# A change to a kernel

A Trainium2 kernel in raw Bass. Each change is traced through the code before it is run; then its result is given, and at the end why.

## The inputs

From the reference program:

~~~python
D_MODEL = 1024
BATCH = 1
SEQ = 256
DEPTH = 2
GRID_W = 64
CTX_LEN = 256
N_EVEN = (DEPTH + 1) // 2
N_ODD = DEPTH // 2
D_FF = 4 * D_MODEL
NORM_EPS = 1e-6
NEG_INF = -1e30
FNET_GROUPS = 8
FNET_GROUP_W = 64
FNET_W = FNET_GROUPS * FNET_GROUP_W
SSD_HEAD_DIM = 64
SSD_HEADS = 24
SSD_GROUPS = 4
SSD_HPG = SSD_HEADS // SSD_GROUPS
SSD_STATE = 128
SSD_INNER = SSD_HEADS * SSD_HEAD_DIM
SSD_CONV_DIM = SSD_INNER + 2 * SSD_GROUPS * SSD_STATE
SSD_CONV_W = 5
SSD_CHUNK = 128
EVEN_IN = FNET_W + SSD_INNER + SSD_CONV_DIM + 2 * SSD_HEADS
EVEN_MIX = FNET_W + SSD_INNER
HEAD_DIM = 64
WIN_Q_HEADS = 8
WIN_KV_HEADS = 2
WIN_GQA = WIN_Q_HEADS // WIN_KV_HEADS
WIN_RADIUS = 128
WIN_BLOCK = 128
NA_HEADS = 8
NA_ROWS = 8
NA_COLS = 16
ODD_IN = (WIN_Q_HEADS + 2 * WIN_KV_HEADS) * HEAD_DIM + 3 * NA_HEADS * HEAD_DIM
ODD_MIX = (WIN_Q_HEADS + NA_HEADS) * HEAD_DIM
ROPE_THETA = 10000.0
kernel_name = "hybrid_fourier_ssd_window_na_prefix_trunk"
~~~

The reference program's inputs, by name, type and shape:

~~~text
x: float32 [1, 256, 1024]
c: float32 [1, 1024]
ctx: float32 [1, 256, 1024]
c_ctx: float32 [1024]
w_mod: float32 [2, 1024, 6144]
b_mod: float32 [2, 6144]
norm_mix_g: float32 [2, 1024]
norm_ff_g: float32 [2, 1024]
w_ff1: float32 [2, 1024, 4096]
w_ff2: float32 [2, 4096, 1024]
w_in_even: float32 [1, 1024, 4656]
conv_w: float32 [1, 5, 2560]
conv_b: float32 [1, 2560]
dt_bias: float32 [1, 2, 24]
a_log: float32 [1, 2, 24]
d_skip: float32 [1, 24]
ssd_norm_g: float32 [1, 1536]
w_out_even: float32 [1, 2048, 1024]
w_in_odd: float32 [1, 1024, 2304]
q_norm_win: float32 [1, 64]
k_norm_win: float32 [1, 64]
sink_win: float32 [1, 8]
q_norm_na: float32 [1, 64]
k_norm_na: float32 [1, 64]
rpb_na: float32 [1, 8, 15, 31]
w_out_odd: float32 [1, 1024, 1024]
~~~

## The kernel

This version passes the check below. Parts that the changes do not touch are left out, as marked.

~~~python
import math
from contextlib import ExitStack
import concourse.bass as bass
from concourse import mybir
import numpy as np
ALU = mybir.AluOpType
ACT = mybir.ActivationFunctionType
AX = mybir.AxisListType.X
F32 = mybir.dt.float32
F32R = mybir.dt.float32r
P = 128
D = 1024
SEQ = 256
CTX = 256
T = SEQ + CTX
NCH = T // P
KT = D // P
NMOD = 6 * KT
D_FF = 4 * D
EPS = 1e-6
NEG = -1e30
GRID_W = 64
FN_W = 512
FN_T = FN_W // P
G = 4
R = 6
HD = 64
GX = R * HD
XT = GX // P
NS = 128
NH = G * R
INNER = NH * HD
COL_Z = FN_W
COL_X = COL_Z + INNER
COL_B = COL_X + INNER
COL_C = COL_B + G * NS
COL_DT = COL_C + G * NS
CONV_T = (INNER + 2 * G * NS) // P
CONV_W = 5
PADW = SEQ + CONV_W - 1
RING = 4
BASE = 16512
AHEAD = 2
LEAD = 3
FF_CHUNKS = D_FF // D
QUADS = 4
MG0 = 3
MI0 = NMOD // (MG0 * QUADS)
NR0 = MG0 + 1
MU0 = NR0 * KT
MR0 = 3
MRH = 2 * MR0
HT = KT // 2
MG1 = FF_CHUNKS
MI1 = NMOD // (MG1 * QUADS)
MR1 = 4
MOD_WITH = (0, 1, 2, 4, 5, 7, 9, 11, 13, 14)
MOD_AFTER = (0, 2, 4, 5, 7, 8, 10, 11)
MOD_ROW, MOD_COL, MOD_ADD = 14, 15, 15
B_GEMM = (0, 1)
B_TR = 2
B_AUX = (3, 7)
B_SEG = 4
B_Y = 6
B_TOK = (4, 5, 6, 7)
X_BANKS = (3, 5, 6, 0, 1)
SCAN_F = (2, 3, 0, 1)
SCAN_B = (3, 2, 1, 0)
STATES = [("f", 2), ("b", 3), ("f", 3), ("b", 2), ("f", 0), ("b", 1)]
NQ = 16
NKH = 10
ODD_AT = {"qn": (768, SEQ), "kn": (1280, T), "qw": (0, SEQ), "kw": (512, T)}
ODD = [(kind, int(i), ODD_AT[kind][0] + P * int(i), ODD_AT[kind][1]) if kind != "v" else ("v", int(i), 640 if i == "0" else 1664 + P * int(i), T)
       for kind, i in (q.split(".") for q in ("v.0 kw.0 kn.0 kn.1 v.1 qw.0 qw.1 v.2 qw.2 qw.3 kn.2 qn.0 qn.1 kn.3 qn.2 qn.3 v.3 v.4").split())]
NORM_FF0, NORM_MIX1, NORM_FF1 = ("norm", 0, "ff"), ("norm", 1, "mix"), ("norm", 1, "ff")
LEADS = [NORM_FF0, NORM_MIX1, NORM_FF1]
LEAD_BANKS = (4, 5)
HOISTED = 3
HI_ON_ACT = (0, 1, 2, 4, 6)
MOD_AFTER_LEAD = (3, 4, 6, 7, 8, 9, 10, 11)
# ... lines 81 to 89 left out
    dftw = np.zeros((P, 2 * P))
# ... lines 91 to 95 left out
    dfts = np.zeros((P, 2, SEQ))
# ... lines 97 to 126 left out
ATTN = [(t, qt) for t in range(8) for qt in range(2)]
NORM0 = ("norm", 0, "mix")
PICK_W = 64
C0_A = 4 * P + PICK_W
C0_W = 6 * P + 2 * P + 2 * SEQ + PICK_W
EVEN_W = SEQ // 2 + 1
C1_W = 2 * SEQ + 4 * P + 2 * P
def script():
    s = [("vecs",)]
    pending, due = [], []
    def unit_done():
        for d in due:
            d[0] -= 1
        while due and due[0][0] <= 0:
            s.append(due.pop(0)[1])
    def mods(g, k):
        s.append(("mu", g, k))
        unit_done()
        if k == KT - 1:
            due.extend([[1, ("mrow", g)], [2, ("mcol", g)]])
    s.append(("xsq",))
    s += [("xin", f) for f in range(HT)]
    s += [("mu", 0, k) for k in (0, 1)] + [("xnt", f) for f in (0, 1)]
    s += [("mu", 0, k) for k in (2, 3, 4)] + [("xnt", f) for f in (2, 3)]
    s += [("mu", 0, k) for k in (5, 6, 7)] + [("wload", u) for u in range(2)]
    s += [("mrow", 0), ("xnt", 4), ("xnt", 5), ("mcol", 0), ("wsplit", 0), NORM0, ("xnt", 6), ("xnt", 7), ("xin", HT)]
    s += [("mu", 1, 0), ("mu", 1, 1), ("early", 0), ("mu", 1, 2), ("mu", 1, 3), ("early", 1), ("mu", 1, 4), ("mu", 1, 5),
          ("mu", 1, 6), ("mu", 1, 7), ("wload", 2), ("prime",), ("mrow", 1), ("early", 2), ("mcol", 1), ("early", 3), ("half",)]
    s += [("xin", f) for f in range(HT + 1, KT)]
    def gemm(kind, i):
        for t in pending:
            s.append(("silu" if ("taps", t) in s else "taps", t))
        s.append(("gemm", kind, i))
        pending[:] = [t for t in pending if ("silu", t) not in s]
        unit_done()
        if kind == "conv":
            pending.append(i)
    rest = [(j, k) for j in range(2, NR0) for k in range(KT)]
    dft = {2: [("dtraw",)], 3: [("dtcol",)], 4: [("dtcum",)], 5: [("arow",)], 6: [("dftw", 0)], 7: [("dfts", 0), ("dftw", 1)], 8: [("dfts", 1), ("dftw", 2)]}
    for n, (kind, t) in enumerate([("conv", t) for t in conv_tiles(0)] + [("fn", t) for t in range(FN_T)]):
        gemm(kind, t)
        for g, k in rest[MOD_WITH[n]:MOD_WITH[n + 1]]:
            mods(g, k)
        s.extend(dft.get(n, []))
    for g, k in rest[MOD_WITH[9]:]:
        mods(g, k)
    s += [("silu", t) for t in pending if ("taps", t) in s]
    pending[:] = [t for t in pending if ("silu", t) not in s]
    s += [("dfts", 2), ("dftw", 3), ("dfts", 3)]
    for g in range(G):
        zs = [("z", XT * g + i) for i in range(XT)]
        if g < G - 1:
            convs = [("conv", t) for t in conv_tiles(g + 1)]
            slots = convs + [None] * (5 - len(convs)) + zs
        else:
            slots = zs + [None] + [("outA", m) for m in range(4)]
        def slot(n):
            if slots[n]:
                gemm(*slots[n])
        def states(i, n):
            for d, ch in STATES[i:i + n]:
                s.append(("state", g, d, ch))
        def mixsplits(half, *tiles):
            if g == G - 1:
                s.extend(("mixsplit", half, f) for f in tiles)
        ch = SCAN_F
        if g == 0:
            s += [("toks", g, c_) for c_ in ch]
            s.append(("cb", g))
            s.append(("seg", g, "f", ch[0]))
        slot(0)
        states(0, 3)
        if g:
            s.append(("ysum", g - 1))
        states(3, 3)
        s.append(("seg", g, "b", ch[0]))
        mixsplits(0, 0)
        last = g == G - 1
        if last:
            s.extend(("xskip", g, i) for i in range(XT))
            s.append(("seg", g, "f", ch[1]))
        slot(1)
        if not last:
            s.extend(("xskip", g, i) for i in range(XT))
        if g:
            s.append(("ynorm", g - 1))
# ... lines 213 to 285 left out
def mlp_plan(layer, after=MOD_AFTER):
    g = [("ff1", m) for m in range(KT)] + [("ff2", m) for m in range(KT)]
    plan = []
    for n, q in enumerate(g):
        plan.append(q)
        if layer == 0 and n in after:
            plan.append(("mod", after.index(n)))
    return plan
def conv_tiles(g):
    return [12 + g, 16 + g] + [XT * g + i for i in range(XT)]
def trunk(nc, x, ctx, w_mod, vectors, w_ff1, w_ff2, w_in_even, w_dt, w_out_even, w_in_odd, rpb_na, w_out_odd,
          consts0, consts1, out):
    steps = script()
    def tile_of(w, t):
        return w[bass.ds(t, 1)].rearrange("t p k n -> (t p) k n")
    def mod_rows(layer, k, col, width):
        return w_mod[layer][P * k:P * k + P, bass.ds(col, width)]
    def source(kind, i):
        if kind == "fn":
            return tile_of(w_in_even, i)
        if kind == "z":
            return tile_of(w_in_even, COL_Z // P + i)
        if kind == "conv":
            return tile_of(w_in_even, COL_X // P + i)
        if kind in ("outA", "outB"):
            return tile_of(w_out_even, KT * (kind == "outB") + i)
        if kind == "outO":
            return tile_of(w_out_odd, i)
        return tile_of(w_in_odd, {o[:2]: o[2] for o in ODD}[(kind, i)] // P)
# ... lines 315 to 321 left out
    def job(key, bank, freed=None, filled=None, n=1):
        if not filled:
            in_full[bank] += n
        if not freed:
            in_free[bank] += n
        jobs[key] = (bank, in_full[bank] - n + 1)
        filled_by[key] = filled or (f"full{bank}", jobs[key][1])
        freed_by[key] = freed or (f"free{bank}", in_free[bank])
        free_before[key] = last.get(bank)
        last[bank] = freed_by[key]
    for st in steps:
# ... lines 333 to 370 left out
        elif k == "mlp":
# ... lines 372 to 376 left out
            if st[1] == 0:
                job(st + ("mrow",), B_AUX[1], filled=("mfull_done", MG1), freed=("row_done", NR0 + MG1))
                job(st + ("mcol",), B_TR, filled=("mcol_done", NR0 + MG1), freed=("modc_done", NR0 + MG1))
            consumed += [None] * (FF_CHUNKS * 2 * KT - 4) + [(f"full{b}", in_full[b] - i) for i in (1, 0) for b in B_GEMM]
# ... lines 381 to 389 left out
        elif k == "lead":
            j = LEADS.index(st[1])
            job(st, B_Y, filled=("shift_done", j + 1), freed=("cvec_done", j + 1))
            if st[1] != NORM_MIX1:
                for i, b in enumerate(B_GEMM):
                    job(st + (i,), LEAD_BANKS[i], filled=(f"full{b}", in_full[b] + 1), freed=("zr_done", 2 * j + i + 1))
        elif k == "norm":
            n_sq += 1
            n_var += 1
            job(st, B_AUX[0], freed=("var_done", n_var))
        elif k == "dtraw":
            job(st, B_AUX[0], freed=("dtrow_done", 1))
        elif k == "dtcol":
            job(st, B_AUX[0], freed=("dtv_done", 1))
        elif k == "arow":
            job(st, B_AUX[0], freed=("arow_done", 1))
        elif k == "dtcum":
            job(st, B_AUX[0], freed=("dtx_done", 2))
            job(st + ("tot",), B_AUX[0], freed=("dtx_done", 3))
        elif k == "dftw":
            for q in range(2):
                job(st + (q,), (B_AUX[0], B_Y)[q], freed=("vf_done", 2 * st[1] + q + 1))
        elif k == "dfts":
            n_mix += 1
            job(st, B_TR, freed=("mix_done", n_mix))
        elif k == "toks":
            job(st, (B_TR, B_Y)[nk % 2], freed=("xdt_done", nk))
        elif k == "ynorm":
            n_mix += XT
        elif k == "vtok":
            job(st, B_TR, freed=("vtok_done", nk))
        elif k == "ysum":
            n_var += 1
            job(st, B_TR, freed=("var_done", n_var))
        elif k == "state":
            job(st, (B_AUX + (B_Y,))[(nk - 1) % 3], freed=("ent_done", nk))
        elif k == "cb":
            job(st, B_AUX[0])
        elif k == "hstat":
            job(st, B_AUX[n_aux % 2], freed=("hv_done", nk))
            n_aux += 1
        elif k == "yoff":
            for i, (q, none) in enumerate((("f", SCAN_F[0]), ("b", SCAN_B[0]))):
                if st[2] != none:
                    job(st + (q,), B_SEG + i)
        elif k == "y":
            job(st, (B_Y, B_TR)[(nk - 1) % 2])
        elif k == "rot":
            job(st, B_Y)
        elif k == "dup":
            job(st, B_TR, freed=("kd_done", st[1] + 1))
# ... lines 441 to 457 left out
    with ExitStack() as stack:
        at = [BASE]
        assert BASE % 256 == 128
        def place(name, shape, dt=F32, offset=None):
            size = 4 * int(np.prod(shape[1:]))
            if offset is None:
                grain = 256 if size >= 1024 else 64
                at[0] += (at[0] % 64 and 64 - at[0] % 64) + (grain == 256) * ((BASE - at[0]) % 256 // 64 * 64)
                offset = at[0]
                at[0] += size
            assert offset + size <= 229344, (name, offset, size)
            return nc.alloc_sbuf_tensor_at(name, shape, dt, offset=offset)
# ... lines 470 to 536 left out
        wdt = place("wdt", [P, KT, 2 * NH], offset=o)
# ... lines 538 to 540 left out
        arow = place("arow", [2 * NH, T], offset=o + 6912)
# ... lines 542 to 569 left out
        dftw = c0[:, C0_A + 2 * P:C0_A + 4 * P]
        dfts = c0[:, C0_A + 4 * P:C0_W].rearrange("p (k l) -> p k l", k=2)
# ... lines 572 to 589 left out
        rows = nc.dram_tensor("acum_rows", (2 * G, NCH, R, P), F32, kind="Internal").ap()
        ps = stack.enter_context(nc.psum_tensor("ps", [P, 8, 512], F32))
        sem = lambda n: stack.enter_context(nc.semaphore(n))
# ... lines 593 to 606 left out
        S = {n: sem(n) for n in names}
# ... lines 608 to 615 left out
        def signalled(what):
            return S[what] if what in S else (bank_full if what[:4] == "full" else bank_free)[int(what[-1])]
        def filled(key):
            what, n = filled_by[key]
            return signalled(what), n
        def emptied(key):
            what, n = free_before[key]
            return signalled(what), n
        def filling(key):
            return bank_full[jobs[key][0]]
        def ledger():
            counts, last_result = {}, []
            def signal(s_):
                counts[s_] = counts.get(s_, 0) + 1
                last_result[:] = [s_, counts[s_]]
                return s_
            def freeing(key):
                what, n = freed_by[key]
                last_result[:] = [signalled(what), n]
                return signalled(what)
            def latest():
                return tuple(last_result)
            return signal, freeing, latest, counts
        def operands(st):
            if st[1] in ("outA", "outB"):
                half = int(st[1] == "outB")
                return mix_hi[half], mix_lo[half]
            return a_hi, a_lo
        odd_tokens = {o[:2]: o[3] for o in ODD}
        def tokens(st):
            return odd_tokens.get(st[1:], SEQ if st[1] == "outO" else T)
# ... lines 647 to 678 left out
        def step_used(st, f):
            if f < KT - 1:
                return pair_used, (KT - 1) * LEADS.index(st) + f + 1
            return lead_full[st][1]
        reader = {("norm", 0, "ff"): ("gemm", "outA", KT - 1),
                  ("norm", 1, "mix"): ("mlp", 0), "attn": ("gemm", "v", 4), ("norm", 1, "ff"): ("gemm", "outO", KT - 1)}
        def readers(st):
            r = reader.get(st)
            if r and r[0] == "mlp":
                return [(bank_full[b], jobs[r + (b,)][1] - 1 + FF_CHUNKS * KT) for b in B_GEMM]
            return [filled(r)] if r else []
        def entering(d, ch):
            i = scans[d].index(ch) - 1
            return None if i < 0 else i
        def y_jobs(g, ch):
            return [q for q in [("y", g, ch), ("yoff", g, ch, "f"), ("yoff", g, ch, "b")] if q in jobs]
        def st_S(i, par):
            return ("S", i, par)
        def exponential_done(i, par):
            if ATTN[i][0] < 4:
                return exp_done, i + 1
            what, n = freed_by[st_S(i, par)]
            return signalled(what), n
        def decay_tile(c):
            return eys[3] if c == 14 else eys[c % 3]
        def head_col(st):
            return NH * dirs[st[2]] + R * st[1]
        def rms_of(st):
            if st[0] == "norm":
                return None
            return nt[:, qk_n[st[1:]] % 2, 0:odd_tokens[st[1:]]]
        def ktile(kind, i):
            if kind[0] == "q":
                return qT[:, i + 4 * (kind == "qn"), :]
            return kT[:, i + (kind == "kn"), :]
        def slot_free(u):
            what, n = consumed[u - RING]
            return signalled(what), n
        def loop_slot_free(st, n):
            k, back = (n - RING, 0) if n >= RING else (n - RING + 2 * KT, 1)
            b, first = jobs[st + (B_GEMM[k % 2],)]
            return bank_full[b], first + k // 2 - back * KT, KT
        def moving_rows(w_, u, half):
            return w_[:, u % RING, 4 * half:4 * half + 4, :].rearrange("p k n -> p (k n)")
# ... lines 723 to 725 left out
        def _(sp):
            def load(u, src):
                if u >= RING:
                    sp.wait_ge(*slot_free(u))
                sp.dma_start(raw[:, u % RING, :, :], src).then_inc(raw_in[u % RING], 16)
            def fetch(n):
                j, kk = n // KT, n % KT
                if j < 2:
                    if n >= MRH:
                        sp.wait_ge(mu_used, n - MRH + 1)
                    src = mod_rows(0, kk, 0, 2 * D).rearrange("p (a c) -> p a c", a=2)[:, :, 4 * P * j:4 * P * j + 4 * P]
                    sp.dma_start(mhalf[:, n % MRH, :, :], src).then_inc(modh_in[n % MRH], 16)
                    return
                m = n - 2 * KT
                sp.wait_ge(mu_used, n - MR0 + 1 if m >= MR0 else 2 * KT)
                sp.dma_start(mring[:, m % MR0, :], mod_rows(0, kk, QUADS * MI0 * P * (j - 1), QUADS * MI0 * P)).then_inc(mod_in[m % MR0], 16)
            def fetch_rows(c):
                g, ch = seg_l[2 * c][1], seg_l[2 * c][3]
                for di in range(2):
                    sp.dma_start(decay_tile(c)[:, di, :, :], rows[G * di + g, ch:ch + 1, :, :].broadcast_to([P, R, P])).then_inc(rows_in[c % 3][di], 16)
            for st in steps:
                if st == ("arow",):
                    sp.wait_ge(arow_done, 1)
                    for dg in range(2 * G):
                        sp.dma_start(rows[dg].rearrange("c r l -> r c l"), arow[R * dg:R * dg + R, :].rearrange("r (c l) -> r c l", c=NCH)).then_inc(rows_out, 16)
                elif st == ("dftw", 0):
                    sp.wait_ge(rows_out, 16 * 2 * G)
                    fetch_rows(0)
                elif st == ("dfts", FN_T - 1):
                    sp.wait_ge(*filled(st))
                    fetch_rows(1)
                    sp.wait_ge(mu_used, MU0)
                    fetch_rows(2)
                elif st[0] == "y" and y_n[st] + 3 < NCH * G and y_n[st] + 3 != 14:
                    sp.wait_ge(*filled(st))
                    fetch_rows(y_n[st] + 3)
                elif st == ("ygate", G - 2):
                    sp.wait_ge(*filled(("y", G - 2, SCAN_F[-1])))
                    sp.wait_ge(gated, G - 1)
                    fetch_rows(14)
                if st[0] == "mu":
                    _, j, kk = st
                    n = KT * j + kk
                    if j < 2:
                        fetch(n)
                    elif n + MR0 < MU0:
                        fetch(n + MR0)
                elif st == ("xsq",):
                    for t in range(NCH):
                        src = (x, ctx)[t // 2][0, P * (t % 2):P * (t % 2) + P, :]
                        sp.dma_start(xload[:, t, :], src).then_inc(x_in[t], 16)
                elif st == ("prime",):
                    sp.dma_start(wdt[:, :, :], w_dt).then_inc(wdt_in, 16)
                    sp.dma_start(c0[:, C0_A:C0_W], consts0[:, C0_A:C0_W]).then_inc(dft_in, 16)
                elif st[0] in ("wload", "gemm"):
# ... lines 781 to 793 left out
                elif st == ("mlp", 1):
                    u0 = unit[st]
                    j0 = [jobs[st + (b,)][1] for b in B_GEMM]
                    def fetch(cc, n, first):
                        k, back = (n - RING) % (2 * KT), int(n < RING)
                        if first and back:
                            sp.wait_ge(*slot_free(u0 + n))
                        elif k < KT:
                            sp.wait_ge(bank_full[B_GEMM[k % 2]], j0[k % 2] + k // 2 - back * (KT // 2) + cc * (KT // 2))
                        else:
                            sp.wait_ge(unit_done, k - KT + 1 - back * KT + cc * KT)
                        src = tile_of((w_ff1, w_ff2)[n >= KT], cc * KT + (FF_CHUNKS * KT + n % KT))
                        sp.dma_start(raw[:, (u0 + n) % RING, :, :], src).then_inc(raw_in[(u0 + n) % RING], 16)
# ... lines 807 to 811 left out
                elif st[0] == "mlp":
                    L = st[1]
# ... lines 814 to 833 left out
            for q in range(4):
                t, c_ = q // 2, 512 * (q % 2)
                sp.wait_ge(fin_done, q + 1)
                sp.dma_start(out[0, P * t:P * t + P, c_:c_ + 512], fin[:, t, c_:c_ + 512]).then_inc(out_in, 16)
            sp.wait_ge(out_in, 64)
        @block.gpsimd
        def _(pool):
# ... lines 841 to 848 left out
            for st in steps:
# ... lines 850 to 864 left out
                elif st[0] == "state":
                    _, g, d, ch = st
                    n, di = st_n[st], dirs[d]
                    pool.wait_ge(xdt_done, tok_n[("toks", g, ch)] + 1)
                    pool.wait_ge(dtx_done, 3)
                    if n >= 4:
                        pool.wait_ge(*filled(st_l[n - 4]))
                    if n % 4 >= 2 and g:
                        pool.wait_ge(*filled(("y", g - 1, SCAN_F[-1])))
                    pool.tensor_tensor(heads(xws[n % 4]), heads(xdt[:, di, ch, :]),
                                       dts["dte"][:, ch, NH * di + R * g:NH * di + R * g + R].unsqueeze(2).broadcast_to([P, R, HD]),
                                       ALU.mult).then_inc(xw_done, 1)
        @block.scalar
        def _(act):
            signal, freeing, latest, counts = ledger()
            def high(u, passes=0):
                act.wait_ge(raw_in[u % RING], 16 * (u // RING + 1) + passes)
                nc.scalar.activation(w_hi[:, u % RING, :, :], raw[:, u % RING, :, :], ACT.Copy).then_inc(hi_done, 1)
            def shift_high(st):
                L, sh = st[1], shift_of[st]
                act.wait_ge(modc_done, mods_ready[st])
                nc.scalar.activation(shp[:, :, 0:2], mod[:, L, sh:sh + KT, :], ACT.Copy).then_inc(signal(shh_done), 1)
            def plain_high(st, f):
# ... lines 888 to 906 left out
                act.wait_ge(*latest())
                nc.scalar.activation(a_hi[:, f, c_:c_ + ntok], u32[:, f % 2, 0:ntok], ACT.Copy).then_inc(signal(vhi_done), 1)
            act.dma_start(vec[:, :, :], vectors).then_inc(vec_in, 16)
            act.dma_start(c0[:, 0:C0_A], consts0[:, 0:C0_A]).then_inc(c0_in, 16)
            for st in steps:
# ... lines 912 to 960 left out
                        if f >= 2:
                            act.wait_ge(split_done, split_at[st] + f - 1)
                        else:
                            act.wait_ge(vsplit_done, KT * j + KT - 1 + f)
                        for i in range(ntok // SEQ):
                            last_half = i == ntok // SEQ - 1
                            nc.scalar.activation(u32[:, f % 2, SEQ * i:SEQ * i + SEQ], nt[:, f % 2, SEQ * i:SEQ * i + SEQ], ACT.Identity,
                                                 bias=mod[:, st[1], shift_of[st] + f, i:i + 1], scale=coefA[:, f, i:i + 1]).then_inc(signal(uo_done if last_half else act_seq), 1)
                        if f in HI_ON_ACT:
                            act.wait_ge(*latest())
                            if st != NORM_FF1:
                                act.wait_ge(*step_used(st, f))
                            nc.scalar.activation(a_hi[:, f, 0:ntok], u32[:, f % 2, 0:ntok], ACT.Copy).then_inc(signal(ahi_done), 1)
                        if f == 1 and st != NORM_FF1:
                            act.wait_ge(*filled(("lead", st)))
                            nc.scalar.activation(crow[0:4, :], ps[0:4, jobs[("lead", st)][0], 0:2 * P], ACT.Copy).then_inc(signal(crow_done), 1)
                        if f == (KT - 1 if st == NORM_FF1 else 4):
                            high(u0 + 4)
                elif k == "dtraw":
                    act.wait_ge(wdt_in, 16)
                    nc.scalar.activation(wdt_hi[:, :, :], wdt[:, :, :], ACT.Copy).then_inc(signal(wdthi_done), 1)
                elif k == "dtcol":
                    act.wait_ge(dtv_done, 1)
                    nc.scalar.activation(dts["t2"][:, :, :], dts["tmp"][:, :, :], ACT.Abs).then_inc(signal(act_seq), 1)
                    act.wait_ge(*latest())
                    nc.scalar.activation(dts["t3"][:, :, :], dts["t2"][:, :, :], ACT.Exp, scale=-1.0).then_inc(signal(dte_done), 1)
                    act.wait_ge(*latest())
                    nc.scalar.activation(dts["ea"][:, :, :], dts["t3"][:, :, :], ACT.Ln, bias=1.0).then_inc(signal(dtln_done), 1)
                elif k == "dfts":
                    b = jobs[st][0]
                    act.wait_ge(*filled(st))
                    if st[1]:
                        act.wait_ge(mix_done, st[1])
                    nc.scalar.activation(sines, ps[:, b, :].rearrange("p (s t) -> p s t", s=2)[:, :, EVEN_W:SEQ], ACT.Copy).then_inc(signal(sines_done), 1)
                elif k == "arow":
                    b = jobs[st][0]
                    act.wait_ge(*filled(st))
                    nc.scalar.activation(arow[:, :], ps[0:2 * NH, b, :], ACT.Copy).then_inc(signal(arow_done), 1)
                elif k == "dtcum":
                    b = jobs[st][0]
                    act.wait_ge(*filled(st))
                    nc.scalar.activation(acum[:, :, :], ps[:, b, 0:192].rearrange("p (c h) -> p c h", c=NCH), ACT.Copy).then_inc(signal(act_seq), 1)
                    nc.scalar.activation(dts["ea"][:, :, :], ps[:, b, 0:192].rearrange("p (c h) -> p c h", c=NCH), ACT.Exp).then_inc(signal(dtx_done), 1)
                    nc.scalar.activation(dts["dte"][:, :, :], ps[:, b, 192:384].rearrange("p (c h) -> p c h", c=NCH), ACT.Exp).then_inc(signal(dtx_done), 1)
                    b = jobs[st + ("tot",)][0]
                    act.wait_ge(*filled(st + ("tot",)))
                    nc.scalar.activation(dts["tot"][:, :, :], ps[:, b, 0:192].rearrange("p (c h) -> p c h", c=NCH), ACT.Exp).then_inc(signal(dtx_done), 1)
                elif k == "xin":
                    b = jobs[st][0]
# ... lines 1010 to 1081 left out
                elif k == "xskip":
                    _, g, i = st
                    act.wait_ge(xbc_done, 5 * g + 3 + i)
                    if g == G - 1:
                        act.wait_ge(*filled(("y", g - 1, SCAN_F[-1])))
                    nc.scalar.activation(mixF[:, FN_T + XT * g + i, :], xbc[:, g % 2, 2 + i, :], ACT.Copy,
                                         scale=dsk[:, XT * g + i:XT * g + i + 1]).then_inc(signal(xskip_done), 1)
# ... lines 1089 to 1092 left out
                elif k == "seg":
                    n, di = seg_n[st], dirs[st[2]]
                    ey = decay_tile(n // 2)
                    if n == 0:
                        act.wait_ge(dtx_done, 3)
                    act.wait_ge(rows_in[n // 2 % 3][di], 16 * (n // 6 + 1))
                    for r in range(R):
# ... lines 1100 to 1103 left out
                elif k == "ygate":
                    g = st[1]
                    act.wait_ge(gated, g + 1)
                    nc.scalar.activation(gate[:, :, :], mixF[:, FN_T + XT * g:FN_T + XT * g + XT, :], ACT.Square).then_inc(signal(ysq_done), 1)
                elif k == "ysum":
                    b = jobs[st][0]
# ... lines 1110 to 1166 left out
                elif k == "mlp":
                    L = st[1]
# ... lines 1169 to 1171 left out
                    def one_pass(cc, first, last):
                        n = 0
                        for kind, m in plan:
# ... lines 1175 to 1194 left out
                            if n == MOD_ROW:
                                act.wait_ge(mcol_done, NR0 + cc)
                                act.wait_ge(mfull_done, 1 + cc)
                                nc.scalar.activation(mrow[:, 0:MI1 * P], ps[:, B_AUX[1], 0:MI1 * P], ACT.Copy).then_inc(row_done, 1)
                            n += 1
                    one_pass(0, True, False)
# ... lines 1201 to 1229 left out
        def _(dve):
            v = nc.vector
            signal, freeing, latest, counts = ledger()
            def low(u, passes=0):
                dve.wait_ge(hi_done, u + 1 + passes)
                v.tensor_tensor(w_lo[:, u % RING, :, :], raw[:, u % RING, :, :], w_hi[:, u % RING, :, :].bitcast(F32),
                                ALU.subtract).then_inc(lo_done, 1)
            def gating(st):
                n, i, b = z_n[st], st[2] % XT, jobs[st][0]
                dve.wait_ge(zt_done, n + 1)
                if i == 0 and n:
                    dve.wait_ge(*filled(("ysum", st[2] // XT - 1)))
                v.scalar_tensor_tensor(out=gate[:, i, :], in0=zt[:, :], scalar=1.0, in1=ps[:, b, :],
                                           op0=ALU.add, op1=ALU.mult).then_inc(signal(gate_done), 1)
            def residual(st, key, m, L, gate_tile):
                b = jobs[key][0]
                dve.wait_ge(*filled(key))
                halves = tokens(st) // SEQ
                for i in range(halves):
                    hs = hT[:, m, SEQ * i:SEQ * i + SEQ]
                    v.scalar_tensor_tensor(out=hs, in0=ps[:, b, SEQ * i:SEQ * i + SEQ],
                                               scalar=mod[:, L, gate_tile, i:i + 1], in1=hs, op0=ALU.mult, op1=ALU.add).then_inc(signal(h_done if i == halves - 1 else dve_seq), 1)
# ... lines 1252 to 1264 left out
            def plain_low(st, f):
                j, ntok, c_ = LEADS.index(st), width_of[st], first_col[st]
                dve.wait_ge(vhi_done, KT * j + f + 1)
                v.tensor_tensor(a_lo[:, f, c_:c_ + ntok], u32[:, f % 2, 0:ntok], a_hi[:, f, c_:c_ + ntok].bitcast(F32), ALU.subtract).then_inc(vsplit_done, 1)
            v.memset(coefA[:, 0, 0:1], 0.0).then_inc(signal(hid_done), 1)
            v.memset(coefA[:, 0, 1:2], 0.0).then_inc(signal(hid_done), 1)
            for st in steps:
# ... lines 1272 to 1346 left out
                    def scaled(f):
                        if KT * j + f >= 2:
                            dve.wait_ge(uo_done, KT * j + f - 1)
                        v.tensor_tensor(nt[:, f % 2, 0:ntok], hT[:, f, 0:ntok], rms, ALU.mult).then_inc(signal(nt_done), 1)
# ... lines 1351 to 1363 left out
                            dve.wait_ge(*latest())
                        v.tensor_tensor(a_lo[:, f, 0:ntok], u32[:, f % 2, 0:ntok], a_hi[:, f, 0:ntok].bitcast(F32), ALU.subtract).then_inc(signal(split_done), 1)
                        if f + 2 < KT:
                            scaled(f + 2)
                        if f == (KT - 1 if st == NORM_FF1 else 4):
                            dve.wait_ge(ccol_done, j + 1)
                            v.tensor_copy(cvec[:, :, :], ps[:, jobs[("lead", st)][0], 2 * P:2 * P + 4].rearrange("p (t s) -> p t s", t=2)).then_inc(cvec_done, 1)
                            for i in range(2):
                                dve.wait_ge(*lead_full[st][i])
                                if st == NORM_MIX1:
                                    to = vT[:, :] if ODD[i][0] == "v" else ktile(*ODD[i][:2])
                                else:
                                    to = hr[:, i, 0:ntok]
                                    if st == NORM_FF1:
                                        dve.wait_ge(hq_done, FF_CHUNKS * KT)
                                v.tensor_tensor(to, ps[:, LEAD_BANKS[i], 0:ntok], rms, ALU.mult).then_inc(zr_done, 1)
                        if f == (KT - 1 if st == NORM_FF1 else 5):
                            low(u0 + 4)
                elif k == "dtraw":
                    dve.wait_ge(wdthi_done, 1)
                    v.tensor_tensor(wdt_lo[:, :, :], wdt[:, :, :], wdt_hi[:, :, :].bitcast(F32), ALU.subtract).then_inc(signal(wdtlo_done), 1)
                    b = jobs[st][0]
                    dve.wait_ge(*filled(st))
                    v.tensor_copy(dtrow[:, :], ps[0:2 * NH, b, :]).then_inc(signal(dtrow_done), 1)
                elif k == "dtcol":
                    b = jobs[st][0]
                    dve.wait_ge(*filled(st))
                    v.tensor_tensor(dts["tmp"][:, :, :], ps[:, b, 0:192].rearrange("p (c h) -> p c h", c=NCH),
                                             bc[:, None, 48:96].broadcast_to([P, NCH, 48]), ALU.add).then_inc(signal(dtv_done), 1)
                    dve.wait_ge(dte_done, 1)
                    v.tensor_scalar(dts["dt"][:, :, :], dts["t3"][:, :, :], 1.0, None, ALU.add).then_inc(signal(dve_seq), 1)
                    dve.wait_ge(*latest())
                    v.tensor_scalar(dts["dt"][:, :, :], dts["dt"][:, :, :], -1.0, None, ALU.add).then_inc(signal(dve_seq), 1)
                    dve.wait_ge(*latest())
                    v.tensor_tensor(dts["dt"][:, :, :], dts["t3"][:, :, :], dts["dt"][:, :, :], ALU.subtract).then_inc(signal(dve_seq), 1)
                    dve.wait_ge(dtln_done, 1)
                    dve.wait_ge(*latest())
                    v.tensor_tensor(dts["dt"][:, :, :], dts["dt"][:, :, :], dts["ea"][:, :, :], ALU.add).then_inc(signal(dve_seq), 1)
                    dve.wait_ge(*latest())
                    v.scalar_tensor_tensor(out=dts["dt"][:, :, :], in0=dts["tmp"][:, :, :], scalar=0.0, in1=dts["dt"][:, :, :],
# ... lines 1404 to 1406 left out
                elif k == "gemm":
# ... lines 1408 to 1410 left out
                    if st[1] == "fn":
                        dve.wait_ge(*filled(st))
                        if st[2] >= 2:
                            dve.wait_ge(*filled(("dftw", st[2] - 2, 1)))
                        v.tensor_copy(uf[:, st[2] % 2, :], ps[:, b, :]).then_inc(signal(uf_done), 1)
                    elif st[1] == "z":
# ... lines 1417 to 1445 left out
                elif k == "dftw":
                    if st[1]:
                        dve.wait_ge(*filled(("dfts", st[1] - 1)))
                    for q in range(2):
                        b = jobs[st + (q,)][0]
# ... lines 1451 to 1462 left out
                elif k == "toks":
                    _, g, ch = st
                    if ch == SCAN_F[0]:
                        if g == 0:
                            dve.wait_ge(*filled(("dfts", FN_T - 1)))
                        else:
                            for q in y_jobs(g - 1, SCAN_F[-1]):
# ... lines 1470 to 1476 left out
                elif k == "state":
# ... lines 1478 to 1485 left out
                    if st_n[st] % len(STATES) == 0:
                        dve.wait_ge(dtx_done, 3)
                    if old is None:
                        v.tensor_copy(hent[:, di, new, :], ps[:, b, 0:GX]).then_inc(signal(ent_done), 1)
                    else:
                        v.tensor_tensor(heads(hent[:, di, new, :]), heads(hent[:, di, old, :]),
                                            dts["tot"][:, ch, NH * di + R * g:NH * di + R * g + R].unsqueeze(2).broadcast_to([P, R, HD]), ALU.mult).then_inc(signal(dve_seq), 1)
                        dve.wait_ge(*latest())
                        v.tensor_tensor(hent[:, di, new, :], hent[:, di, new, :], ps[:, b, 0:GX], ALU.add).then_inc(signal(ent_done), 1)
# ... lines 1495 to 1559 left out
                    def one_pass(cc, first, last):
                        for n in range(2 * KT):
                            if not (last and n >= 2 * KT - AHEAD) and not (first and n < HOISTED):
                                low(u0 + n + AHEAD, cc * (2 * KT))
                            if n < KT:
                                dve.wait_ge(hq_done, h0 + n + 1 + cc * KT)
                                v.tensor_copy(b_hi[:, n, 0:SEQ], hq[:, n % 2, 0:SEQ]).then_inc(hidhi_done, 1)
                                dve.wait_ge(hidhi_done, h0 + n + 1 + cc * KT)
                                v.tensor_tensor(b_lo[:, n, 0:SEQ], hq[:, n % 2, 0:SEQ], b_hi[:, n, 0:SEQ].bitcast(F32),
                                                ALU.subtract).then_inc(hid_done, 1)
# ... lines 1570 to 1573 left out
                elif k == "mlp":
                    L = st[1]
# ... lines 1576 to 1630 left out
                elif k == "hnorm":
# ... lines 1632 to 1637 left out
                    if qk_n[st[1:]]:
                        dve.wait_ge(qn_done, qk_n[st[1:]])
                    v.tensor_tensor(c_, r_, r_, ALU.mult).then_inc(signal(dve_seq), 1)
                    dve.wait_ge(*latest())
                    v.scalar_tensor_tensor(out=c_, in0=ps[:, b, 0:odd_tokens[st[1:]]], scalar=HD * EPS, in1=c_, op0=ALU.add, op1=ALU.mult).then_inc(signal(hv_done), 1)
                    v.scalar_tensor_tensor(out=x_, in0=x_, scalar=vt[:, 2, g_q[st[1]]:g_q[st[1]] + 1],
                                           in1=r_, op0=ALU.mult, op1=ALU.mult).then_inc(signal(dve_seq), 1)
                    dve.wait_ge(hv_done, qk_n[st[1:]] + 1)
                    v.tensor_scalar(c_, c_, -0.5 / HD, 1.5, ALU.mult, ALU.add).then_inc(signal(dve_seq), 1)
                    dve.wait_ge(*latest())
                    v.tensor_tensor(x_, x_, c_, ALU.mult).then_inc(signal(qn_done), 1)
                elif k == "rot":
                    x_ = ktile(*st[1:])[:, 0:SEQ]
# ... lines 1651 to 1709 left out
                elif k == "out":
                    dve.wait_ge(grow_done, 2)
                    dve.wait_ge(htok_done, 4)
                    for q in range(4):
                        t, c_ = q // 2, 512 * (q % 2)
                        dve.wait_ge(*filled(("acc", q)))
                        v.tensor_tensor(nt[:, q % 2, :], ps[:, B_TOK[q], :], grow[:, c_:c_ + 512], ALU.mult).then_inc(signal(dve_seq), 1)
                        dve.wait_ge(*latest())
                        v.tensor_tensor(fin[:, t, c_:c_ + 512], nt[:, q % 2, :], fin[:, t, c_:c_ + 512], ALU.add).then_inc(signal(fin_done), 1)
        @block.tensor
        def _(pe):
            mm = nc.tensor.matmul
            def product(out_ap, n, hi, lo, ntok, ready=None):
                for k in range(KT):
                    if ready:
                        pe.wait_ge(ready[0], ready[1] + k)
                    for j, (w_, x_) in enumerate(((w_hi, hi), (w_hi, lo), (w_lo, hi))):
                        ins = mm(out_ap, w_[:, n % RING, k, :], (x_[k][:, 0:ntok] if type(x_) is list else x_[:, k, 0:ntok]), start=(k == 0 and j == 0), stop=(k == KT - 1 and j == 2))
                return ins
            def pair_product(outs, tiles_, hi, lo, ntok, ready, second_waits, ks=range(KT)):
                def part(i, k):
                    for j, (w_, x_) in enumerate(((w_hi, hi), (w_hi, lo), (w_lo, hi))):
                        ins = mm(outs[i], w_[:, tiles_[i] % RING, k, :], (x_[k][:, 0:ntok] if type(x_) is list else x_[:, k, 0:ntok]), start=(k == 0 and j == 0), stop=(k == KT - 1 and j == 2))
                    return ins
# ... lines 1734 to 1742 left out
            def row_product(b, unit_, kk, width):
                for q in range(QUADS):
                    ins = mm(ps[32 * q:32 * q + 32, b, 0:width], sil32[:, kk, :], unit_[:, width * q:width * q + width],
                             start=(kk == 0), stop=(kk == KT - 1), skip_group_check=True)
                return ins
            def columns(b, n):
                for i in range(n):
                    ins = mm(ps[:, b, 2 * QUADS * i:2 * QUADS * i + 2 * QUADS], mrow[:, P * i:P * i + P], pick, start=True, stop=True)
                return ins
            n_sq = 0
            for st in steps:
# ... lines 1754 to 1807 left out
                    def part(i, kk):
                        for q, (w_, x_) in enumerate(((w_hi, a_hi), (w_hi, a_lo), (w_lo, a_hi))):
                            ins = mm(ps[:, LEAD_BANKS[i], 0:ntok], w_[:, slot + i, kk, :], x_[:, kk, c_:c_ + ntok], start=(kk == 0 and q == 0), stop=(kk == KT - 1 and q == 2))
                        return ins
# ... lines 1812 to 1860 left out
                elif k == "dtcum":
# ... lines 1862 to 1872 left out
                    if free_before[st + ("tot",)]:
                        pe.wait_ge(*emptied(st + ("tot",)))
                    mm(ps[:, b, 0:192], ones, dts["dta"][:, :, :].rearrange("p c h -> p (c h)"), start=True, stop=True).then_inc(filling(st + ("tot",)), 1)
                elif k == "early" or (k == "gemm" and st in starts):
                    ks = range(KT)
# ... lines 1878 to 1950 left out
                elif k == "arow":
                    pe.wait_ge(dtx_done, 3)
                    b = jobs[st][0]
                    if free_before[st]:
# ... lines 1955 to 2004 left out
                elif st == ("mlp", 1):
                    u0, h0 = unit[st], FF_CHUNKS * KT
                    def quarter(q, u, m, begin, end):
                        t, half = q // 2, q % 2
                        for j, (x_, w_) in enumerate(((b_hi, w_hi), (b_hi, w_lo), (b_lo, w_hi))):
                            ins = mm(ps[:, B_TOK[q], :], x_[:, m, P * t:P * t + P], moving_rows(w_, u, half), start=(begin and j == 0), stop=(end and j == 2))
                        return ins
                    def rows_of_h():
                        pe.wait_ge(h_done, mlp_h[1])
                        for q in range(4):
                            t, half = q // 2, q % 2
                            key = ("htok", q)
                            b = jobs[key][0]
                            if free_before[key]:
                                pe.wait_ge(*emptied(key))
                            for i in range(4):
                                ins = nc.tensor.transpose(ps[:, b, P * i:P * i + P], hT[:, 4 * half + i, P * t:P * t + P], ident)
                            ins.then_inc(filling(key), 1)
                    def one_pass(cc, first, last):
# ... lines 2024 to 2038 left out
                        for m in range(KT - 2 if last else KT):
# ... lines 2040 to 2044 left out
                            for q in range(4):
                                ins = quarter(q, u, m, first and m == 0, False)
                            ins.then_inc(unit_done, 1)
                        if last:
                            for q in range(4):
# ... lines 2050 to 2059 left out
                elif k == "mlp":
                    L = st[1]
# ... lines 2062 to 2186 left out
_INS = ["x", "ctx", "w_mod", "vectors", "w_ff1", "w_ff2", "w_in_even", "w_dt", "w_out_even", "w_in_odd", "rpb_na", "w_out_odd"]
def vectors(inputs):
    get = lambda name: np.asarray(inputs[name])
    out = np.zeros((P, 4, P), np.float32)
    cols = [get("b_mod").reshape(-1, P), get("norm_mix_g").reshape(-1, P), get("norm_ff_g").reshape(-1, P)]
    out[:, 0, :] = np.concatenate(cols).T
    out[:, 1, 0:120] = np.concatenate([get("conv_w")[0].reshape(-1, P), get("conv_b")[0].reshape(-1, P)]).T
    cols = [get("ssd_norm_g")[0].reshape(-1, P), get("c").reshape(-1, P), get("c_ctx").reshape(-1, P)]
    cols += [np.tile(get(name), (1, 2)) for name in ("q_norm_win", "k_norm_win", "q_norm_na", "k_norm_na")]
    out[:, 2, 0:32] = np.concatenate(cols).T
    out[:, 3, :] = np.concatenate([get(name).reshape(-1) for name in ("a_log", "dt_bias", "d_skip", "sink_win")])
    return out
def tiled(w):
    a = np.asarray(w)
    a = a.reshape(-1, a.shape[-2] // D, KT, P, a.shape[-1] // P, P)
    return a.transpose(0, 1, 4, 3, 2, 5).reshape(-1, P, KT, P)
def neighbour_bias(rpb):
    rows = np.arange(SEQ) // GRID_W
    cols = np.arange(SEQ) % GRID_W
    r = rows[None, :] - rows[:, None] + 7
    c = np.clip(cols[None, :] - cols[:, None] + 15, 0, 30)
    first = np.clip(cols - 8, 0, GRID_W - 16)[:, None]
    inside = (cols[None, :] >= first) & (cols[None, :] < first + 16)
    a = np.where(inside, np.asarray(rpb)[0][:, r, c], np.float32(NEG))
    return a.reshape(8, 2, P, SEQ).transpose(2, 1, 0, 3)
def laid_out(inputs):
    arrays = {name: np.asarray(inputs[name]) for name in _INS if name not in ("w_dt", "vectors")}
    arrays["vectors"] = vectors(inputs)
    w_in = arrays["w_in_even"][0]
    arrays["w_dt"] = w_in[:, COL_DT:].reshape(KT, P, 2 * NH).transpose(1, 0, 2)
    arrays["w_in_even"] = tiled(w_in[:, :COL_DT])
    for name in ("w_ff1", "w_ff2", "w_out_even", "w_in_odd", "w_out_odd"):
        arrays[name] = tiled(arrays[name])
    rows = np.asarray(inputs["w_ff2"])[1].reshape(-1, P, KT, P)
    arrays["w_ff2"] = np.concatenate([arrays["w_ff2"][:FF_CHUNKS * KT], rows])
    arrays["rpb_na"] = neighbour_bias(arrays["rpb_na"])
    return {name: np.ascontiguousarray(arrays[name]) for name in _INS}
def kernel(**inputs):
# ... lines 2225 to 2232 left out
    for name, a in arrays.items():
        maps[f"in_{name}"] = a
        args.append(nc.dram_tensor(f"in_{name}", a.shape, _mybir.dt.from_np(a.dtype), kind="ExternalInput").ap())
    args.append(nc.dram_tensor("out_0", (1, SEQ, D), _mybir.dt.float32, kind="ExternalOutput").ap())
# ... lines 2237 to 2240 left out
~~~

## The check

Each version is built for the chip and then run in the instruction-level simulator with its race detector on. The run must end, and the outputs must be finite and agree with the reference within bounds. A version can fail by a data race, a semaphore race, a deadlock, NaN or inf, wrong values, a read of memory that it has not written, or a refusal by the build. The simulator fills memory that was never written with NaN and refuses most reads of bytes that still belong to an earlier tile.

## Change 1, to the kernel above

~~~diff
--- before.py
+++ after.py
@@ -54,7 +54,7 @@
 MG1 = FF_CHUNKS
 MI1 = NMOD // (MG1 * QUADS)
 MR1 = 4
-MOD_WITH = (0, 1, 2, 4, 5, 7, 9, 11, 13, 14)
+MOD_WITH = (0, 1, 2, 3, 4, 5, 6, 7, 8, 9)
 MOD_AFTER = (0, 2, 4, 5, 7, 8, 10, 11)
 MOD_ROW, MOD_COL, MOD_ADD = 14, 15, 15
 B_GEMM = (0, 1)
@@ -162,17 +162,24 @@
         if kind == "conv":
             pending.append(i)
     rest = [(j, k) for j in range(2, NR0) for k in range(KT)]
-    dft = {2: [("dtraw",)], 3: [("dtcol",)], 4: [("dtcum",)], 5: [("arow",)], 6: [("dftw", 0)], 7: [("dfts", 0), ("dftw", 1)], 8: [("dfts", 1), ("dftw", 2)]}
+    dft = {1: [("wdt",)], 2: [("dtraw",)], 3: [("dtcol",)], 4: [("dtcum",)], 5: [("arow",)], 6: [("dftw", 0)], 7: [("dfts", 0), ("dftw", 1)], 8: [("dfts", 1), ("dftw", 2)]}
     for n, (kind, t) in enumerate([("conv", t) for t in conv_tiles(0)] + [("fn", t) for t in range(FN_T)]):
         gemm(kind, t)
         for g, k in rest[MOD_WITH[n]:MOD_WITH[n + 1]]:
             mods(g, k)
         s.extend(dft.get(n, []))
-    for g, k in rest[MOD_WITH[9]:]:
-        mods(g, k)
+    late = rest[MOD_WITH[9]:]
+    def fill(n):
+        for q in late[:n]:
+            mods(*q)
+        del late[:n]
+    fill(2)
     s += [("silu", t) for t in pending if ("taps", t) in s]
     pending[:] = [t for t in pending if ("silu", t) not in s]
-    s += [("dfts", 2), ("dftw", 3), ("dfts", 3)]
+    s += [("dfts", 2), ("dftw", 3)]
+    fill(1)
+    s.append(("dfts", 3))
+    fill(1)
     for g in range(G):
         zs = [("z", XT * g + i) for i in range(XT)]
         if g < G - 1:
@@ -191,7 +198,10 @@
                 s.extend(("mixsplit", half, f) for f in tiles)
         ch = SCAN_F
         if g == 0:
-            s += [("toks", g, c_) for c_ in ch]
+            for c_ in ch:
+                s.append(("toks", g, c_))
+                fill(1)
+            unit_done()
             s.append(("cb", g))
             s.append(("seg", g, "f", ch[0]))
         slot(0)
@@ -405,7 +415,7 @@
             job(st, B_AUX[0], freed=("arow_done", 1))
         elif k == "dtcum":
             job(st, B_AUX[0], freed=("dtx_done", 2))
-            job(st + ("tot",), B_AUX[0], freed=("dtx_done", 3))
+            job(st + ("tot",), B_Y, freed=("dtx_done", 3))
         elif k == "dftw":
             for q in range(2):
                 job(st + (q,), (B_AUX[0], B_Y)[q], freed=("vf_done", 2 * st[1] + q + 1))
@@ -976,7 +986,7 @@
                             nc.scalar.activation(crow[0:4, :], ps[0:4, jobs[("lead", st)][0], 0:2 * P], ACT.Copy).then_inc(signal(crow_done), 1)
                         if f == (KT - 1 if st == NORM_FF1 else 4):
                             high(u0 + 4)
-                elif k == "dtraw":
+                elif k == "wdt":
                     act.wait_ge(wdt_in, 16)
                     nc.scalar.activation(wdt_hi[:, :, :], wdt[:, :, :], ACT.Copy).then_inc(signal(wdthi_done), 1)
                 elif k == "dtcol":
@@ -1379,9 +1389,10 @@
                                 v.tensor_tensor(to, ps[:, LEAD_BANKS[i], 0:ntok], rms, ALU.mult).then_inc(zr_done, 1)
                         if f == (KT - 1 if st == NORM_FF1 else 5):
                             low(u0 + 4)
-                elif k == "dtraw":
+                elif k == "wdt":
                     dve.wait_ge(wdthi_done, 1)
                     v.tensor_tensor(wdt_lo[:, :, :], wdt[:, :, :], wdt_hi[:, :, :].bitcast(F32), ALU.subtract).then_inc(signal(wdtlo_done), 1)
+                elif k == "dtraw":
                     b = jobs[st][0]
                     dve.wait_ge(*filled(st))
                     v.tensor_copy(dtrow[:, :], ps[0:2 * NH, b, :]).then_inc(signal(dtrow_done), 1)
~~~

### Trace

1. The diff, hunk by hunk.
 - `MOD_WITH` becomes `(0, 1, ..., 9)`: fewer `mu` units of row groups 2 and 3 are placed beside the conv and fn gemms.
 - `dft` gains `1: [("wdt",)]`, a new step after the second gemm.
 - The loop over `rest[MOD_WITH[9]:]` becomes `late`, drained by `fill(2)`, `fill(1)`, `fill(1)` around `dfts` and `dftw`. This touches `mring`, `mod_in`, `mu_used`.
 - The `toks` steps of group 0 get `fill(1)` each, then a bare `unit_done()`. This moves `mrow`/`mcol` of group 3 (banks 7 and 2).
 - The `dtcum` "tot" job moves from bank 3 (`B_AUX[0]`) to bank 6 (`B_Y`).
 - ScalarE's `wdt_hi` copy moves from `dtraw` to `wdt`.
 - VectorE's `wdt_lo` subtract moves from `dtraw` to `wdt`; the `dtrow` copy stays at `dtraw`.

2. Placement of the `mu` units. `rest` has 16 entries: indices 0..7 are (2, 0..7) and 8..15 are (3, 0..7). The nine gemm positions n = 0..8 take `rest[n:n+1]`, so rest[0]..rest[8] are placed there.
 - `late` is rest[9]..rest[15], seven entries.
 - `fill(2)` emits (3,1), (3,2).
 - After `("dfts", 2), ("dftw", 3)`, `fill(1)` emits (3,3).
 - Then `("dfts", 3)` is appended, and the next `fill(1)` emits (3,4).
 - The four `toks` are followed by (3,5), (3,6), (3,7) and nothing.
 All 16 units appear once and in ascending order, so no unit is lost.

3. `mrow`/`mcol` bookkeeping. `mods` runs `unit_done()` before it extends `due`. For group 2, (2,7) comes at n = 7. The gemm at n = 8 emits `("mrow", 2)` and the following (3,0) emits `("mcol", 2)`. For group 3, (3,7) follows the third `toks`. The `toks` themselves do not call `unit_done`, so the bare call emits `("mrow", 3)` and the gemm of `slot(0)` emits `("mcol", 3)`. Each appears once, after its eighth unit. The bank hand-over is generated from the step order by `free_before` in `job`. The job lines for these steps are left out, and nothing printed contradicts them.

4. `tot` in bank 6. Does anything address the old bank? ScalarE reads `b = jobs[st + ("tot",)][0]` after `act.wait_ge(*filled(st + ("tot",)))`. TensorE waits `emptied(st + ("tot",))` if there is an earlier user, and increments `filling(st + ("tot",))`, which is `bank_full[6]`. `freed=("dtx_done", 3)` is the count after the `tot` Exp. The next bank 6 job in the step order is `("dftw", 0)` with q = 1, whose `free_before` is then `dtx_done` 3. The code that writes `b` in that TensorE branch is partly left out, but its `emptied`/`filling` use is by key. One matmul writes 192 columns, within the 512 of a bank. No fault is found here.

5. The `wdt` split. Who fills `wdt`? SP loads it at `("prime",)` with `then_inc(wdt_in, 16)`. `prime` precedes all conv gemms, and ScalarE waits `wdt_in, 16`. VectorE waits `wdthi_done, 1` before reading `wdt_hi`, and signals `wdtlo_done`. The step precedes `dtraw`, so `dtrow` is still copied after `filled(st)`. The `wdt` step adds no job. Whether the `wdt_hi`/`wdt_lo` bytes belong to another buffer until the n = 2 gemm depends on placements that are left out; that stays open.

6. SP's fetching of `mring` against the new order. SP walks `steps` in order. The lines for units with j ≥ 2 are `elif n + MR0 < MU0: fetch(n + MR0)`, with `MR0 = 3` and `MU0 = NR0 * KT = 4 * 8 = 32`. The unit numbered n therefore triggers the load for n + 3:
 - the first trip, n = 16 at (2,0), issues fetch(19);
 - a middle trip, n = 27 at (3,3), issues fetch(30);
 - the last trip that fetches, n = 28 at (3,4), issues fetch(31);
 - n = 29, 30, 31 issue none.
 fetch(31) has m = 31 - 16 = 15, slot 15 % 3 = 0, waits `mu_used >= 29`, and increments `mod_in[0]`.

7. What SP does at the `dfts` step. The printed branch for `("dfts", FN_T - 1)`, that is `("dfts", 3)`, reads: `sp.wait_ge(*filled(st))`, `fetch_rows(1)`, `sp.wait_ge(mu_used, MU0)`, `fetch_rows(2)`. SP thus stops there until `mu_used` is 32, the count after all 32 `mu` units. Can it reach 32 while SP stands there?
 - By step 2, the units before `("dfts", 3)` end at (3,3), n = 27. By step 6, the loads issued so far end at n = 30.
 - The load for n = 31 is issued at `("mu", 3, 4)`, which follows `("dfts", 3)` in `steps`, on the same SP stream.
 - TensorE can run units 28, 29 and 30 from their loads. Unit 31 needs a row block that SP has not issued.

8. Could another queue or an earlier line issue fetch(31)? `fetch` for layer 0 is defined inside SP's function, and its own wait `mu_used >= n - MR0 + 1` puts load 31 after unit 28 is used. Some lines of the `wload`/`gemm` branch are left out; the first loads 16..18 are not printed elsewhere and may stand there. The printed schedule puts load 31 at unit 28, and slot 0 of the ring still holds the block of unit 28 (m = 12, 12 % 3 = 0) until that unit is used. A load of 31 issued on SP ahead of step `("dfts", 3)` would have to wait for unit 28, and nothing printed does so.

9. Does the old order avoid this? There, rest[14:] was drained before `("dfts", 2)`, so unit 28 and its fetch(31) were passed by SP before the `mu_used` wait. The wait was then only for TensorE to catch up. The change puts units 28..31 behind the wait, so the wait now covers work that its own queue still has to feed.

10. The circle in numbers. SP waits `mu_used >= 32`. `mu_used` counts units finished: `fetch`'s wait for `n - MR0 + 1` before it overwrites the slot of unit n - 3 shows that. Unit 31's completion requires load 31 on `mod_in[0]`. Load 31 stands behind SP's wait. The highest value reachable is 31, and no timing of the other engines changes it. SP then never issues its later weight loads, `fetch_rows(2)` or the output stores either.

11. Order of failure. The bank move and the `mrow`/`mcol` moves are consistent by construction. The placement of the `wdt` split remains unproven, but nothing printed shows an overlap. The circle of step 10 is certain on every schedule, since the program order on SP alone fixes it. The forecast is that the run stops with SP waiting on `mu_used` at 31 or fewer and TensorE waiting for the last row block: a deadlock.

Verdict before the run: it deadlocks (chance of passing: 3 in 100).

### Result

The version deadlocked.

~~~text
DeadlockException: Deadlock detected!
simulate(): machine quiescent with 25 timeline(s) still parked — deadlock:
  Core 0: PE waits for SP, SP waits for PE.
  The program has branches, so an instruction said to be still to come may never run.
  Core 0: PE is stuck at I-6303 (Matmult, kernel.py:1756): mod_in0 (Sem126) is 80 and must be >= 96. SP I-238 (DMACopy, kernel.py:751) would add 16, but comes 2 instructions after I-235, where SP is stuck.
  Core 0: SP is stuck at I-235 (DMACopy, kernel.py:755): mu_used (Sem151) is 31 and must be >= 32. PE I-6306 (Matmult, kernel.py:1
~~~

## Trying a fix

Steps 7 and 10 found this. PE is stuck for `mod_in0` at 96, its sixth load, and has 80; SP I-238 would supply it but stands behind I-235, where SP holds `mu_used` 31 and needs 32. The message is cut after that.

~~~diff
--- before.py
+++ after.py
@@ -765,4 +765,5 @@
                     sp.wait_ge(*filled(st))
                     fetch_rows(1)
+                elif st == ("cb", 0):
                     sp.wait_ge(mu_used, MU0)
                     fetch_rows(2)
~~~

`("cb", 0)` follows all four `toks` and unit (3, 7), so SP has issued load 31 before it waits for 32. Row fetch 2 still precedes fetch 3 at the first `y`, and the first two `seg` tiles keep their fetches. The risk is a left-out placement: a tile written by `toks` or by fetch 1 may share bytes with `mring`, guarded until now only by the order before `dfts` 3. That keeps the chance moderate. Chance of passing: 64 in 100.

The patched version passed the check.

The run confirms that the circle is gone and that no second fault shows in the simulator; the patched version was not run on a chip. The patch cures the fault and keeps all of change 1. It gives up the earlier place of `fetch_rows(2)` in SP's order. The wait could stand as early as `("toks", 0, SCAN_F[0])`, which follows `("mu", 3, 4)`. The forecast's worry about shared bytes rested on left-out placements, and the check found no such fault.

## Why change 1 failed

The deciding rule is program order on SP, taken from the code: a queue that waits for a count must already have issued every load that the count needs and that this queue itself is to issue. Before the change all `mu` steps stood ahead of `("dfts", 3)`, which protected the wait. A chip would likely hang too (not run): the Trainium skill's DMA page says that a DMA's semaphore wait happens on the issuing sequencer before dispatch.

The trace in hindsight. The forecast was right, by the true cause. Steps 6 and 7 decided it, and step 10's ceiling matches the message. Step 8 rested partly on left-out `wload`/`gemm` lines; the message settles it, since it names the load behind SP's wait as the missing one. Step 5's open doubt about where `wdt_hi` and `wdt_lo` lie, and step 4's move of `tot` to bank 6, are settled for the simulator: the patched version keeps both and passes. On a chip neither is run.

To carry over. When a change moves steps past a step at which a queue waits for a count that those steps raise, check whether that same queue must still issue a load those moved steps need, counting its prefetch distance.
